# A change to a kernel

A Trainium2 kernel in raw Bass. Each change is traced through the code before it is run; then its result is given, and at the end why.

## The inputs

From the reference program:

~~~python
D_MODEL = 1024
BATCH = 1
SEQ = 1024
DEPTH = 1
GLA_HEADS = 4
GLA_KEY_DIM = D_MODEL // 2
GLA_VALUE_DIM = D_MODEL
GLA_HEAD_K = GLA_KEY_DIM // GLA_HEADS
GLA_HEAD_V = GLA_VALUE_DIM // GLA_HEADS
GATE_RANK = 16
GATE_NORMALIZER = 16.0
CHUNK = 64
POOL_GROUPS = 4
POOL_WIDTH = D_MODEL // 2
POOL_GROUP_W = POOL_WIDTH // POOL_GROUPS
POOL_OUT_GROUP_W = D_MODEL // POOL_GROUPS
POOL_WINDOWS = (2, 4, 8, 16)
N_BRANCHES = 2
D_FF = -(-8 * D_MODEL // (3 * 256)) * 256
IN_WIDTH = 2 * GLA_KEY_DIM + 2 * GLA_VALUE_DIM + 2 * GATE_RANK + POOL_WIDTH + N_BRANCHES * D_MODEL
EPS = 1e-6
ML_HEADS = 4
ML_QK = 64
ML_V = 128
ML_CONV = 4
ML_CHUNK = 64
MLA_HEADS = 8
MLA_NOPE = 64
MLA_ROPE = 32
MLA_V = 64
MLA_Q_RANK = 256
MLA_KV_RANK = 128
ROPE_THETA = 10000.0
Q_BLOCK = 128
D_FF_2 = 4 * D_MODEL
ML_WIDTH = ML_HEADS * ML_V
MLA_WIDTH = MLA_HEADS * MLA_V
MIX_WIDTH = ML_WIDTH + MLA_WIDTH
QK_COLS = 2 * ML_HEADS * ML_QK
GATE_COLS = 2 * ML_HEADS
_drawn_inputs = setup_inputs
def setup_inputs(seed=0):
    out = dict(first_inputs(seed))
    for name, value in second_inputs(seed + 1).items():
        if name != "x":
            out[name + "_2"] = value
    return out
def setup_inputs(seed=0):
    import zlib
    import numpy as np
    out = dict(_drawn_inputs(seed))
    spreads = {}
    factors = {'b_decay_fwd': 3.6,
     'b_decay_bwd': 3.493,
     'conv_b_2': 23.009,
     'q_norm_2': 6.955,
     'kv_norm_2': 4.3,
     'ml_head_norm_2': 8.0}
    for name, (base, spread) in spreads.items():
        noise = np.random.default_rng([zlib.crc32(name.encode()), seed]).standard_normal(out[name].shape)
        drawn = base * np.exp(spread * noise) if base else spread * noise
        out[name] = jnp.asarray(drawn.astype(out[name].dtype))
    for name, factor in factors.items():
        out[name] = (out[name] * factor).astype(out[name].dtype)
    return out
~~~

## The kernel

This version passes the check below. Parts that the changes do not touch are left out, as marked.

~~~python
import itertools
from contextlib import ExitStack
import concourse.bass as bass
from concourse import mybir
ALU = mybir.AluOpType
ACT = mybir.ActivationFunctionType
AX = mybir.AxisListType
F32 = mybir.dt.float32
F32R = mybir.dt.float32r
I32 = mybir.dt.int32
BF16 = mybir.dt.bfloat16
P = 128
D = 1024
T = 1024
KT = D // P
HALF = 512
EPS = 1e-6
# ... lines 18 to 21 left out
BIG = 3.0e38
# ... lines 23 to 39 left out
U_QKV = U_IN2 + N_IN2
U_WO2 = U_QKV + 16
# ... lines 42 to 92 left out
    for first, versions, at, free in ((0, (1, 2, 3), [order.index(r) for r in range(7)], 7),
                                      (P2, (4, 5, 6, 7), [5, 1, 2, 0, 4, 3, 6], 7)):
# ... lines 95 to 116 left out
class Step:
    def __init__(self, c, s=0, i=0):
        self.c, self.s, self.i = c, s, i
    def __add__(self, k):
        return Step(self.c + k, self.s, self.i)
    def times(self, m, plus=0):
        v = self.c * m + plus
        return self.i * (self.s * m) + v if self.s else v
    @property
    def par(self):
        return self.c % 2
    def nth(self, plus=0):
        v = self.c // 2 + 1 + plus
        return self.i * (self.s // 2) + v if self.s else v
    def landed(self):
        return self.i * (8 * self.s) + LANDED[self.c] if self.s else LANDED[self.c]
SEMS = ("p_norm pt_out w_hi w_split unit_done sq_done sq_added norm_sum norm_mean rstd_ready hi_ready lo_ready "
        "consts_ready vec_loaded vec_t xt_tr cols_ready xt_ev x_spilled gla_loaded "
        "qk_loaded v_loaded r_loaded wup_zero z_ready vt_ready sc_ready kdt_ready kv_ready "
        "o_ready o_sum o_stored z_log vtok_ready e_ready sc_fwd kdtok_ready osq_ready r_silu o_rstd o_hi "
        "rmask_ready z_min la_ready b_step dec_ready qk_weighted sc_tile state_step o_norm o_gate "
        "o_lo wpool_loaded u_loaded yb_ready gates_sig merged_hi pool_consts pool_step "
        "pooled_ready merged_lo yb_scaled merged_ready g_again h_times y_made fin_done "
        "mla_loaded latent_hi rope_sin kr_copied vh_tok p_ready mixa_hi ang_step "
        "latent_lo cs_moved lat_loaded side_sq lat_sum lat_mean lat_rstd lat_normed q_copied q_a q_rope rs_inv mixa_lo s_stat "
        "vh_t s_ready pt_ready pv_ready gates_loaded conv_loaded mv_loaded om_loaded "
        "f_log mq_stored  qk_back w_summed num_copied den_ready hsq_sum conv_silu mv_tok om_sig st_exp h_sq h_rstd mixm_hi ml_consts w_ready "
        "m_step g_step conv_step st_w h_step mixm_lo am_t mv_t st_ready ho_ready "
        "y_scaled x_added out_t out_ev x3_turned x3_out").split()
PAIRED = ("x_loaded o_back gab_loaded  r_stored stored unit_out w_landed x_back x1_spilled").split()
LATER = {"sw_sum": ("z_log", 24), "sw_hi": ("e_ready", 32), "sw_lo": ("state_step", 56),
         "s_product": ("kv_ready", 16), "s_first": ("kdtok_ready", 8), "s_post": ("qk_weighted", 32),
         "s_pre": ("b_step", 24), "b_hi": ("vtok_ready", 8), "b_lo": ("la_ready", 8), "t_made": ("dec_ready", 8),
# ... lines 150 to 156 stand in the diff
OPERANDS = (("r_loaded", 64), ("v_loaded", 64), ("qk_loaded", 128), ("o_stored", 96), ("u_loaded", 64),
            ("gla_loaded", 48), ("wpool_loaded", 16))
ROWS_LATER = (("conv_loaded", 16), ("mla_loaded", 32))
# ... lines 160 to 165 left out
def two_block_kernel(nc, A, out):
    ctx = ExitStack()
    def dram(name, shape):
        return nc.dram_tensor(name, shape, F32, kind="Internal").ap()
# ... lines 170 to 192 left out
    with ctx:
        def sb(name, shape, dt=F32, c=ctx):
            return c.enter_context(nc.sbuf_tensor(name, shape, dt))
        S = {n: ctx.enter_context(nc.semaphore(n)) for n in SEMS}
# ... lines 197 to 202 left out
        def count(name, *v):
            if name in ("op_landed", "x1_back"):
                return S[name][v[0]], (OPERANDS if name == "op_landed" else X1_BACK)[v[0]][1] + v[1]
            if len(v) == 2:
                return S[name][v[0]], LATER_PAIRED[name][1][v[0]] + v[1]
            return S[name], LATER[name][1] + v[0]
# ... lines 209 to 215 left out
        PS = [ctx.enter_context(nc.psum_tensor(f"ps{i}", [P, T], F32)) for i in range(4)]
        acc = sb("acc", [P, KT, T])
        raw = sb("w_raw", [P, 2, KT * P])
        whi = sb("w_hi_t", [P, 2, KT * P], F32R)
        wlo = sb("w_lo_t", [P, 2, KT * P], F32R)
# ... lines 221 to 223 left out
        ident = sb("ident", [P, P])
        ones = sb("ones", [P, P])
        maskb = sb("maskb", [P, P])
        negm = sb("negm", [P, P])
        cols = sb("cols", [P, NVEC])
        small = sb("small", [P, 64])
# ... lines 230 to 264 left out
        with ExitStack() as s:
            kT = sb("kT", [P, 8, T], F32, s)
            Vt = sb("Vt", [P, C, 8, 64], F32, s)
            x4 = sb("x4", [P, 4, T], F32, s)
# ... lines 269 to 280 left out
        def at(name, shape, kb, dt=F32):
            return nc.alloc_sbuf_tensor_at(name, shape, dt, offset=LEFT + int(kb * KB))
        LEFT = 16512
        R0 = 75.5
        ophi = [at(f"op_hi{r}", [P, 4, HALF], R0 + 16 * r, F32R) for r in range(8)]
        oplo = [at(f"op_lo{r}", [P, 4, HALF], R0 + 16 * r + 8, F32R) for r in range(8)]
        fresh = [at(f"op_raw{r}", [P, 4, HALF], R0 + 16 * r + 8) for r in range(8)]
        ophi3 = [at(f"op3_hi{r}", [P, 3, HALF], R0 + 16 * r, F32R) for r in range(8)]
        oplo3 = [at(f"op3_lo{r}", [P, 3, HALF], R0 + 16 * r + 6, F32R) for r in range(8)]
        fresh3 = [at(f"op3_raw{r}", [P, 3, HALF], R0 + 16 * r + 6) for r in range(8)]
        first_block = at("first_block", [P, 4, HALF], R0 + 112)
        s4_first, p6_first = at("sw_sum4", [P, 4 * P], R0 + 98), at("s_p6", [P, HALF], R0 + 112)
# ... lines 293 to 296 left out
        sums_at = {0: (68, R0 + 122, R0 + 120), 1: (R0 + 112, R0 + 114, R0 + 116),
                   P2: (R0 + 120, R0 + 122, R0 + 124), None: (64, 66, 68)}
        wsums_ = {q: [at(f"sw_sum{q}_{i}", [P, 4 * P], kb) for i, kb in enumerate(kbs)] for q, kbs in sums_at.items()}
        first_, u2a, u2b, u3_ = [at(f"s_{n}", [P, HALF], kb) for n, kb in
                                 (("p0", R0 + 128), ("u2", R0 + 130), ("u2_of_1", R0 + 118), ("u3", 70))]
# ... lines 302 to 304 left out
        sqa, sqb_, ssqA, ssqB = [at(n, [P, T], R0 + kb) for n, kb in
                                 (("sq_a", 32), ("sq_b", 36), ("sq_sum_a", 40), ("sq_sum_b", 28))]
        raw_in2, whi_in2, wlo_in2 = (at("w_raw_in2", [P, KT * P], R0 + 12), at("w_hi_in2", [P, KT * P], R0 + 60, F32R),
                                     at("w_lo_in2", [P, KT * P], R0 + 44, F32R))
        g1hi, g1lo = at("g1hi", [P, KT, T], R0 + 64, F32R), at("g1lo", [P, KT, T], R0 + 96, F32R)
        negg = emcol[:, 0:KT]
        sqe, ssqe = at("sq_end", [P, 2, T], R0), at("sq_sum_end", [P, T], R0 + 8)
# ... lines 312 to 317 stand in the diff
        O_ORDER = (0, 1, 2, 3, 4, 6, 7, 5)
        gq, gk, gv, gr = acc[:, 0, :], acc[:, 1, :], acc[:, 2:4, :], acc[:, 4:6, :]
        rmask, bm = acc[:, 6, :], acc[:, 7, :]
        lrT = ssq[0:32, :]
        block = ctx.enter_context(nc.Block())
        def load_unit(sp, u, src, nk=KT, parts=None):
            if u.c >= 2:
                sp.wait_ge(S["w_split"], u.times(1, -1))
            dst = raw[:, u.par, 0:nk * P].rearrange("p (k c) -> p k c", k=nk)
            for (a, b, s_) in parts or [(0, P, src)]:
                sp.dma_start(dst[:, :, a:b], s_).then_inc(S["w_landed"][u.par], 16)
        def head_unit(h, i):
            nk = 2 - i
            return Step(U_QKV + 2 * h + i), nk, slice(h % 4 * 2 * P, (h % 4 * 2 + nk) * P)
        def load_head(sp, h, i, parts):
            u, nk, s = head_unit(h, i)
            if h != 1:
                sp.wait_ge(S["w_split"], u.times(1, -3 if h else -1))
            dst = raw[:, u.par, s].rearrange("p (k c) -> p k c", k=nk)
            for (a, b, s_) in parts:
                sp.dma_start(dst[:, :, a:b], s_).then_inc(S[ODD_HEADS[i][0]] if h % 2 else S["w_landed"][u.par], 16)
        def split_head(pool, h, i):
            u, nk, s = head_unit(h, i)
            r, hi, lo = raw[:, u.par, s], whi[:, u.par, s], wlo[:, u.par, s]
# ... lines 342 to 344 left out
            else:
                pool.wait_ge(S["w_landed"][u.par], u.landed())
            if h in (0, 4):
                pool.wait_ge(S["unit_done"], u.times(1, -1))
            pool.tensor_tensor(hi, r, ones[:, 0:1].to_broadcast([P, nk * P]), ALU.mult).then_inc(S["w_hi"], 1)
            pool.wait_ge(S["w_hi"], u.times(1, 1))
            pool.tensor_tensor(lo, r, hi.bitcast(F32), ALU.subtract).then_inc(S["w_split"], 1)
# ... lines 352 to 354 left out
        def split_unit(pool, u, nk=KT, pieces=1):
            n = nk * P // pieces
            pool.wait_ge(S["w_landed"][u.par], u.landed())
            if u.c >= 2:
                pool.wait_ge(S["unit_done"], u.times(1, -1))
            cuts = [slice(i * n, (i + 1) * n) for i in range(pieces)]
            for s in cuts:
                ins = pool.tensor_tensor(whi[:, u.par, s], raw[:, u.par, s], ones[:, 0:1].to_broadcast([P, n]), ALU.mult)
            ins.then_inc(S["w_hi"], 1)
            pool.wait_ge(S["w_hi"], u.times(1, 1))
            for s in cuts:
                ins = pool.tensor_tensor(wlo[:, u.par, s], raw[:, u.par, s], whi[:, u.par, s].bitcast(F32), ALU.subtract)
            ins.then_inc(S["w_split"], 1)
        def split_hi(act, u):
            act.wait_ge(S["w_landed"][u.par], u.landed())
            act.wait_ge(S["unit_done"], u.times(1, -1))
            act.activation(whi[:, u.par, :], raw[:, u.par, :], ACT.Copy).then_inc(S["w_hi"], 1)
        def split_lo(pool, u):
            pool.wait_ge(S["w_hi"], u.times(1, 1))
            pool.tensor_tensor(wlo[:, u.par, :], raw[:, u.par, :], whi[:, u.par, :].bitcast(F32), ALU.subtract)\
                .then_inc(S["w_split"], 1)
        def mm_unit(pe, u, xhi, xlo, nk=KT, wait_k=None, pair=None, to=None, ks=None, w=None, begin=True, end=True,
                    halves=(0, 1), back=-1):
            pe.wait_ge(S["w_split"], u.times(1, 1))
# ... lines 379 to 395 left out
            if end:
                mm.then_inc(S["unit_done"], 1)
# ... lines 398 to 434 left out
        def norm_mean(dve, name, nk, ps=2):
# ... lines 436 to 440 left out
            dve.reciprocal(tok(0), tok(0)).then_inc(S["norm_mean"], 1)
# ... lines 442 to 448 left out
        def scale_hi(act, k, src, g, hi):
            act.activation(hi[:, k, :], src, ACT.Copy, scale=g).then_inc(S["hi_ready"], 1)
# ... lines 451 to 475 left out
        def store_dve(dve, u, first, before, pair=None):
            dve.wait_ge(S["unit_done"], u.times(1, 1))
# ... lines 478 to 493 left out
        def start_pool(pool):
            pool.memset(ident[:, :], 0.0).then_inc(S["consts_ready"], 1)
            pool.memset(ones[:, :], 1.0).then_inc(S["consts_ready"], 1)
            pool.memset(maskb[:, :], 1.0).then_inc(S["consts_ready"], 1)
            pool.memset(negm[:, :], 0.0).then_inc(S["consts_ready"], 1)
            pool.wait_ge(S["consts_ready"], 4)
            pool.affine_select(out=ident[:, :], in_=ident[:, :], compare_op=ALU.not_equal, fill=1.0, base=0,
                               pattern=[[-1, P]], channel_multiplier=1).then_inc(S["consts_ready"], 1)
            pool.affine_select(out=maskb[:, :], in_=maskb[:, :], compare_op=ALU.is_gt, fill=0.0, base=0,
                               pattern=[[-1, P]], channel_multiplier=1).then_inc(S["consts_ready"], 1)
            pool.affine_select(out=negm[:, :], in_=negm[:, :], compare_op=ALU.is_ge, fill=-BIG, base=0,
                               pattern=[[-1, P]], channel_multiplier=1).then_inc(S["consts_ready"], 1)
# ... lines 506 to 518 left out
        def start_pe(pe):
            pe.wait_ge(S["consts_ready"], N_CONST)
            for h in range(2):
                if h == 1:
                    pe.wait_ge(S["vec_loaded"], 16 * len(VEC_ROWS))
                    pe.transpose(PS[2][:, 0:NVEC], vrow[0:NVEC, :], ident[0:NVEC, 0:NVEC]).then_inc(S["vec_t"], 1)
                pe.wait_ge(S["x_loaded"][h], 16)
                for k in range(KT):
# ... lines 527 to 530 left out
                    for c in range(4):
                        tr = pe.transpose(bank[:, c * P:(c + 1) * P],
                                          xin[:, 4 * h + c, k * P:(k + 1) * P], ident[:, :])
                    tr.then_inc(S["xt_tr"], 1)
# ... lines 535 to 647 left out
        def gla_pe(pe):
# ... lines 649 to 659 left out
            def turn_v(h):
# ... lines 661 to 663 left out
                for half in range(2):
# ... lines 665 to 669 left out
                    for c in range(4):
                        for e in range(2):
                            tr = pe.transpose(PS[2 + half][:, c * 256 + e * P:c * 256 + (e + 1) * P],
                                              gv[:, e, (4 * half + c) * P:(4 * half + c + 1) * P], ident[:, :])
                    tr.then_inc(S["vt_ready"], 1)
# ... lines 675 to 686 left out
            def turn_k(h, d):
# ... lines 688 to 692 left out
                for c in range(C):
                    tr = pe.transpose(PS[2][:, c * P:(c + 1) * P], kd[:, c * P:(c + 1) * P], ident[:, :])
                tr.then_inc(S["kdt_ready"], 1)
# ... lines 696 to 718 left out
            def square_sum(h):
# ... lines 720 to 723 left out
                sum_tokens(pe, 3, [mn]).then_inc(S["o_sum"], 1)
            def spread_norm(h):
                pe.wait_ge(S["o_norm"], 4 * h + 4)
                spread_tokens(pe, 3, mn).then_inc(S["o_sum"], 1)
# ... lines 728 to 768 left out
        def gla_act(act):
# ... lines 770 to 774 left out
            def gate_log(h, d):
                n = 2 * h + d
                bias = col("b_decay_bwd" if d else "b_decay_fwd", h)
# ... lines 778 to 835 left out
        def gla_dve(dve):
# ... lines 837 to 868 left out
            for h in range(GH):
                for d in range(2):
# ... lines 871 to 920 left out
                    for i in range(C - 1):
# ... lines 922 to 926 left out
                        if i == 0:
                            ins = dve.tensor_copy(St[:, d, od[1], :], kv)
                        else:
                            dve.wait_ge(S["state_step"], (C - 1) * n + i)
                            ins = dve.scalar_tensor_tensor(
# ... lines 932 to 1039 left out
        def merge_dve(dve):
# ... lines 1041 to 1047 left out
            def pool(g):
# ... lines 1049 to 1066 left out
                for n, (t, count) in enumerate(edges):
                    ins = dve.scalar_tensor_tensor(out=pooled[:, t:t + 1], in0=pooled[:, t:t + 1],
# ... lines 1069 to 1169 left out
        def add_dve(dve, u, j, ps):
            dve.wait_ge(S["unit_done"], u.times(1, 1))
# ... lines 1172 to 1230 left out
        def t34_lo(dve, i, k):
            r, what = ((2, "T3"), (5, "T4"))[i]
            dve.wait_ge(*count("t_hi", 8 + 4 * i + k + 1))
            dve.wait_ge(*count("t_made", made(what, k)))
            dve.tensor_tensor(lo_of(0, r)[:, k, :], fresh_of(0, r)[:, k, :], hi_of(0, r)[:, k, :].bitcast(F32),
                              ALU.subtract).then_inc(S["t_lo"], 1)
        def t34_hi(act, i, k):
            r, what = ((2, "T3"), (5, "T4"))[i]
            act.wait_ge(*count("t_made", made(what, k)))
# ... lines 1240 to 1361 left out
        def gate_post(dve, p, what):
# ... lines 1363 to 1369 left out
            dve.wait_ge(*count("s_post", posted(p, what)))
# ... lines 1371 to 1375 left out
        def up_post(dve, p, what):
# ... lines 1377 to 1384 left out
            dve.wait_ge(*count("s_post", posted(p, what)))
# ... lines 1386 to 1393 left out
        def mean1_dve(dve):
# ... lines 1395 to 1398 left out
            dve.reciprocal(tok(0), tok(0)).then_inc(S["norm_mean"], 1)
# ... lines 1400 to 1480 left out
        def fin_hi(act, n):
# ... lines 1482 to 1484 left out
            act.activation(g1hi[:, k, :], acc[:, k, :], ACT.Copy, scale=gg[:, k:k + 1]).then_inc(S["hi_ready"], 1)
# ... lines 1486 to 1514 left out
        def in2_weights_pool(pool, i):
            u = Step(U_IN2 + i)
            if i == 0:
                pool.wait_ge(S["w_landed"][u.par], u.landed())
                pool.tensor_tensor(whi_in2[:, :], raw_in2[:, :], ones[:, 0:1].to_broadcast([P, KT * P]), ALU.mult)\
                    .then_inc(S["w_hi"], 1)
                pool.wait_ge(S["w_hi"], u.c + 1)
                pool.tensor_tensor(wlo_in2[:, :], raw_in2[:, :], whi_in2[:, :].bitcast(F32), ALU.subtract)\
                    .then_inc(S["w_split"], 1)
# ... lines 1524 to 1538 left out
        def fin_means(dve):
# ... lines 1540 to 1546 left out
            dve.reciprocal(tok(1), tok(1)).then_inc(S["fin_done"], 1)
# ... lines 1548 to 1563 left out
        def in2_sp(sp):
            for j, t in enumerate(IN2_ORDER):
                if j == 0:
                    sp.wait_ge(*count("s_product", done(LAST[3], 6)))
                    sp.dma_start(raw_in2[:, :].rearrange("p (k c) -> p k c", k=KT),
                                 w_in2[:, :, IN2_COLS[t]:IN2_COLS[t] + P]).then_inc(S["w_landed"][par(U_IN2)], 16)
# ... lines 1570 to 1593 left out
        def in2_pool(pool):
            for j in range(N_IN2):
                if j >= 2:
                    split_unit(pool, Step(U_IN2 + j))
# ... lines 1598 to 1603 stand in the diff
                if j == 0:
                    mm_unit(pe, Step(U_IN2), g1hi, g1lo, ks=FIN, w=(whi_in2, wlo_in2), wait_k=lambda k:
                            pe.wait_ge(S["lo_ready"], OPERAND["mix2"] + FIN.index(k) + 1))
# ... lines 1607 to 1611 left out
                if j == 8:
                    pe.wait_ge(S["g_step"], 3 * C - 1)
                    pe.wait_ge(S["rstd_ready"], NORM_AT["mix2"] + 1)
                    for w, row in enumerate((arow, mrow)):
                        for i in range(C):
                            tr = pe.transpose(PS[2][:, 32 * w + 4 * i:32 * w + 4 * i + 4],
                                              row[:, i * P:(i + 1) * P], ident[0:4, 0:4])
                    tr.then_inc(S["am_t"], 1)
# ... lines 1620 to 1698 left out
        RP = slice(64, 128)
# ... lines 1700 to 1727 left out
        def lat_means(dve):
            for i, n in enumerate((2, 1)):
# ... lines 1730 to 1733 left out
                dve.reciprocal(tok(i), tok(i)).then_inc(S["lat_mean"], 1)
# ... lines 1735 to 1745 left out
        def gates_sp(sp):
            sp.wait_ge(S["x_spilled"], 32)
            sp.wait_ge(S["stored"][U_IN2 % 2], stored2(0))
            sp.dma_start(CSQ.bitcast(I32), A["positions_2"].to_broadcast([64, T])).then_inc(S["mla_loaded"], 16)
# ... lines 1750 to 1761 left out
        def gates_act(act):
            act.wait_ge(S["gates_loaded"], 64)
            bf = small[0:4, 61:62]
            act.activation(lf, fz, ACT.Abs, bias=bf).then_inc(S["f_log"], 1)
            act.wait_ge(S["f_log"], 1)
            act.activation(lf, lf, ACT.Exp, scale=-1.0).then_inc(S["f_log"], 1)
            act.wait_ge(S["f_log"], 2)
            act.activation(lf, lf, ACT.Ln, bias=1.0).then_inc(S["f_log"], 1)
# ... lines 1770 to 1782 left out
        def rows_dve(dve, J):
            dve.wait_ge(S["m_step"], 5)
            s = slice(J * P, T)
            b = slice(J * P, (J + 1) * P)
# ... lines 1787 to 1796 left out
        def conv_dve(dve, t):
            dve.wait_ge(S["ml_consts"], 1)
# ... lines 1799 to 1807 left out
                                         scalar=col("conv_w_2", 4 * k + t), in1=cq[:, t, :],
                                         op0=ALU.mult, op1=ALU.add).then_inc(S["conv_step"], 1)
        ROT, VTH = x4[:, 0, :], x4[:, 3, :]
# ... lines 1811 to 1817 stand in the diff
            for h in range(8):
                q0 = h * 96
                load_head(sp, h, 0, [
# ... lines 1821 to 1823 left out
                if h == 2:
                    sp.wait_ge(S["unit_done"], U_QKV)
                    sp.wait_ge(S["ang_step"], 14)
                    sp.dma_start(kT[RO, :, :], KROPE.rearrange("p (o t) -> p o t", o=1).to_broadcast([32, 8, T]))\
                      .then_inc(S["kr_copied"], 16)
        def mla_pool(pool):
# ... lines 1830 to 1836 stand in the diff
            act.wait_ge(S["vh_t"], h + 1)
            act.activation(Vt[:, :, h, :], turned_values(h).rearrange("p (c e) -> p c e", c=C), ACT.Copy)\
               .then_inc(S["vh_tok"], 1)
        def mla_act(act):
            act.wait_ge(S["unit_done"], U_QKV)
            act.wait_ge(S["cs_moved"], 1)
            for h in range(8):
                uq, uk = Step(U_QKV + 2 * h), Step(U_QKV + 2 * h + 1)
                if h == 3:
                    act.wait_ge(S["mq_stored"], 64)
# ... lines 1847 to 1853 stand in the diff
                    act.wait_ge(S["vh_t"], h)
                act.activation(VTH[RP, :], PS[uk.par][RP, :], ACT.Copy).then_inc(S["unit_out"][uk.par], 1)
                if h:
                    vt_act(act, h - 1)
# ... lines 1858 to 1869 stand in the diff
                if n % 16 == 3 and n > 16:
                    mixa(act, 2 * (n // 16) - 1)
                if 50 <= n < 58 and n % 4 in (2, 3):
# ... lines 1873 to 1881 stand in the diff
            act.wait_ge(S["pt_ready"], n + 1)
# ... lines 1883 to 1888 stand in the diff
        def mixa(act, q):
            k, t, bank = half_of(q)
            act.wait_ge(S["pv_ready"], 8 * (q + 1))
# ... lines 1892 to 1897 left out
        def mla_dve(dve):
            dve.wait_ge(S["unit_done"], U_QKV)
# ... lines 1900 to 1902 left out
            for h in range(8):
                uq = Step(U_QKV + 2 * h)
                q = q_bank(h)
                dve.wait_ge(S["unit_done"], uq.times(1, 1))
                if h:
                    dve.wait_ge(S["q_rope"], h)
                if h == 7:
                    dve.wait_ge(S["kr_copied"], 16)
                dve.tensor_tensor(qT[RO, h, :], q[RO, :], ROT[RO, :], ALU.mult).then_inc(S["q_a"], 1)
                dve.wait_ge(S["q_copied"], h + 1)
                dve.tensor_tensor(x4[RO, 1, :], q[SW, :], ROT[SW, :], ALU.mult).then_inc(S["unit_out"][uq.par], 1)
# ... lines 1914 to 1937 stand in the diff
                    mixa_low(dve, 2 * (n // 16) - 1)
                if 54 <= n < 58:
# ... lines 1940 to 1946 stand in the diff
                pe.wait_ge(S["unit_out"][uk.par], uk.nth())
                if h > 1:
# ... lines 1949 to 1951 left out
                for c in range(C):
                    tr = pe.transpose(turned_values(h)[:, c * 64:(c + 1) * 64], VTH[RP, c * P:(c + 1) * P],
                                      ident[RP, RP])
                tr.then_inc(S["vh_t"], 1)
# ... lines 1956 to 1964 left out
            def scores(n):
                h, i = NQ[n]
                N = (i + 1) * P
# ... lines 1968 to 1974 stand in the diff
                                   kT[0:96, h, b:b + w], start=True, stop=True)
                mm.then_inc(S["s_ready"], 1)
            def turn(n):
                pe.wait_ge(S["p_norm"], n + 1)
# ... lines 1979 to 1985 stand in the diff
                if m == 0:
                    pe.wait_ge(S["vh_tok"], 8)
                if a and i in (0, 4):
                    pe.wait_ge(S["mixa_lo"], 2 * a - (1, 0)[i // 4])
                pe.wait_ge(S["pt_out"], 2 * m + 2)
                for j in range(i + 1):
                    for s in range(2):
                        mm = pe.matmul(PS[3][64 * s:64 * s + 64, i * P:(i + 1) * P], Vt[:, j, 2 * a + s, :],
                                       turned_p[(2 * m + s) % 4][:, j * P:(j + 1) * P], start=(j == 0), stop=(j == i))
                        if j == i:
                            mm.then_inc(S["pv_ready"], 1)
# ... lines 1997 to 2037 left out
        def head_hi(act, h, i):
            if i == 0:
                act.wait_ge(S["qk_back"], 64 * max(h + 1, 2))
            if h == 2:
                act.wait_ge(*count("qk_low", 4))
            act.activation((q_parts, k_high)[i][h], (head_q, head_k)[i][h], ACT.Copy)\
               .then_inc(count("qk_high", 0)[0], 1)
        def head_lo(dve, h, i):
# ... lines 2046 to 2051 left out
            ins = dve.scalar_tensor_tensor(out=lo, in0=x, scalar=1.0, in1=hi.bitcast(F32),
                                           op0=ALU.mult, op1=ALU.subtract)
            ins.then_inc(count("qk_low", 0)[0], 1)
        def mlstm_sp(sp):
# ... lines 2056 to 2061 left out
            for n in range(NS):
# ... lines 2063 to 2073 left out
                if n == 5:
                    sp.wait_ge(S["pv_ready"], 64)
# ... lines 2076 to 2110 left out
        def mask_dve(dve, n):
            J = n % C
# ... lines 2113 to 2117 left out
        def log_weight_act(act, n):
            h, J = n // C, n % C
            act.wait_ge(S["w_ready"], n + 1)
            act.activation(erow[n % ER][:, J * P:T], erow[n % ER][:, J * P:T], ACT.Exp,
                           bias=acol[:, 4 * J + h:4 * J + h + 1]).then_inc(S["st_exp"], 1)
# ... lines 2123 to 2150 left out
        def mlstm_pool(pool):
            def add(n):
                h, J = n // C, n % C
                pool.wait_ge(S["st_w"], n + 1)
                if n == 0:
                    pool.wait_ge(S["pv_ready"], 64)
# ... lines 2157 to 2167 left out
        def outputs(dve, h, first, last):
            den, em = column_sums(0), emcol[:, h:32:4].rearrange("p (c o) -> p c o", o=1)
            for step in range(first, last + 1):
                if step > 1:
                    dve.wait_ge(S["h_step"], HS * h + step - 1)
                if step == 1:
                    dve.wait_ge(S["den_ready"], 2 * h + 2)
                    ins = dve.scalar_tensor_tensor(out=tok(0), in0=den, scalar=-1.0, in1=em,
                                                   op0=ALU.mult, op1=ALU.max)
                if step == 2:
                    ins = dve.tensor_tensor(tok(0), den, tok(0), ALU.max)
                if step == 3:
                    ins = dve.reciprocal(tok(0), tok(0))
                if step == 4:
                    ins = dve.scalar_tensor_tensor(out=tok(1), in0=tok(0), scalar=1.0, in1=tok(0),
                                                   op0=ALU.mult, op1=ALU.mult)
                if step == 5:
                    dve.wait_ge(S["hsq_sum"], 3 * h + 2)
                    ins = dve.scalar_tensor_tensor(out=tok(2), in0=column_sums(1), scalar=1.0 / P, in1=tok(1),
                                                   op0=ALU.mult, op1=ALU.mult)
                if step == 6:
                    ins = dve.tensor_scalar(tok(2), tok(2), EPS, None, ALU.add)
                if step == 7:
                    ins = dve.reciprocal(tok(2), tok(2))
                if step == 8:
                    dve.wait_ge(S["h_rstd"], h + 1)
                    ins = dve.scalar_tensor_tensor(out=tok(0), in0=tok(0), scalar=1.0, in1=tok(2),
                                                   op0=ALU.mult, op1=ALU.mult)
                if step == 9:
                    ins = diagonal(dve, sqb, 0)
                if step == 10:
                    dve.wait_ge(S["num_copied"], 2 * h + 2)
                    dve.wait_ge(S["hsq_sum"], 3 * h + 3)
                    ins = dve.tensor_tensor(hn[h % 2], PS[3][:, :], hn[h % 2], ALU.mult)
                if step == 11:
                    dve.wait_ge(S["om_sig"], h + 1)
                    ins = dve.scalar_tensor_tensor(out=hn[h % 2], in0=hn[h % 2], scalar=col("ml_head_norm_2", h),
                                                   in1=omT[h % 2], op0=ALU.mult, op1=ALU.mult)
                ins.then_inc(S["h_step"], 1)
# ... lines 2207 to 2210 left out
        def mlstm_dve(dve):
            for n in range(NS):
                h, J = n // C, n % C
                s = slice(J * P, T)
                dve.wait_ge(S["st_exp"], n + 1)
                dve.wait_ge(S["st_ready"], n + 1)
                if n == 2:
                    dve.wait_ge(S["pv_ready"], 64)
# ... lines 2219 to 2238 left out
                    low_dve(dve, h - 1)
            outputs(dve, 3, 1, HS)
            low_dve(dve, 3)
# ... lines 2242 to 2248 stand in the diff
                pe.wait_ge(S["h_step"], HS * (h - 2) + 10)
            for c in range(C):
                tr = pe.transpose(turned_at(h)[:, c * P:(c + 1) * P], vTm[:, c * P:(c + 1) * P], ident[:, :])
            tr.then_inc(S["mv_t"], 1)
# ... lines 2253 to 2259 stand in the diff
                pe.wait_ge(S["mv_tok"], 1)
            if n >= 2:
                pe.wait_ge(S["st_w"], n - 1)
            b = slice(J * P, (J + 1) * P)
# ... lines 2264 to 2271 left out
        def sum_columns(pe, i, src, half):
            for c in range(4 * half, 4 * half + 4):
                mm = pe.matmul(column_sums(i)[:, c, :], src[:, c * P:(c + 1) * P], ones[:, 0:1], start=True, stop=True)
# ... lines 2275 to 2313 left out
        HT = (slice(0, HALF), slice(HALF, T))
# ... lines 2315 to 2335 left out
        def wo2_pe(pe):
            def late(k):
# ... lines 2338 to 2361 left out
            mm_unit(pe, first, m2hi, m2lo, ks=(4, 5, 6, 7, 0, 1, 2), wait_k=late, end=False)
# ... lines 2363 to 2365 left out
            for n in range(2, len(TILES2)):
                j, t = TILES2[n]
                mm_unit(pe, Step(U_WO2 + n), m2hi, m2lo, halves=(t,), wait_k=between[n] if n in between else None)
# ... lines 2369 to 2384 left out
        def half_spread(pe, t):
            pe.wait_ge(S["norm_mean"], 3 * (NORM_AT[PM[t]] + 1))
            pe.matmul(PS[2][:, HT[t]], ones[:, :], ssq[:, HT[t]], start=True, stop=True).then_inc(S["norm_sum"], 1)
# ... lines 2388 to 2396 left out
        def x3_turn(pe, t, n):
# ... lines 2398 to 2401 left out
            for c in range(4):
                a = t * HALF + c * P
                tr = pe.transpose(PS[3][:, m % 2 * HALF + c * P:m % 2 * HALF + (c + 1) * P],
                                  acc[:, XO[t][n], a:a + P], ident[:, :])
            tr.then_inc(S["x3_turned"], 1)
        def wo2_act(act):
            def tile(n):
                j, t = TILES2[n]
                u = Step(U_WO2 + n)
                act.wait_ge(S["unit_done"], u.times(1, 1))
# ... lines 2412 to 2488 left out
        def wo2_dve(dve):
# ... lines 2490 to 2495 left out
            def mean(t):
# ... lines 2497 to 2503 left out
                dve.reciprocal(tok(0)[:, c, :], tok(0)[:, c, :]).then_inc(S["norm_mean"], 1)
                dve.wait_ge(S["norm_mean"], 3 * n - 1)
                dve.tensor_tensor(by_tile(ssq[:, :])[:, c, :],
                                  ident[:, :].rearrange("p (o t) -> p o t", o=1).to_broadcast([P, 4, P]),
                                  tok(0)[:, c, :].to_broadcast([P, 4, P]), ALU.mult).then_inc(S["norm_mean"], 1)
# ... lines 2509 to 2534 left out
            def sum34(i, k):
                dve.wait_ge(*count2("t_made", 8))
                if i == 0:
                    ins = dve.tensor_tensor(t_of(2, k), first_block[:, k, :], t_of(1, k), ALU.subtract)
                else:
                    ins = dve.scalar_tensor_tensor(out=t_of(5, k), in0=acc[:, 4 + k, HT[0]], scalar=col(G3, 4 + k),
                                                   in1=t_of(1, k), op0=ALU.mult, op1=ALU.subtract)
                ins.then_inc(S["t_made"], 1)
# ... lines 2543 to 2627 left out
        def weight_sums(pool, p, which):
# ... lines 2629 to 2638 left out
            elif which == 2:
# ... lines 2640 to 2642 left out
                if p == 0:
                    pool.wait_ge(S["unit_done"], U_WO + KT)
# ... lines 2645 to 2653 left out
        def weight_hi(act, m):
# ... lines 2655 to 2663 left out
            if m in (0, 2):
                act.wait_ge(S["unit_done"], U_WO + KT - (1, None, 0)[m])
# ... lines 2666 to 2669 left out
            if M2 <= m < M2 + 2:
                act.wait_ge(S["unit_done"], U_END - 1 + m - M2)
# ... lines 2672 to 2889 left out
        def f2_sp(sp):
            x3_sp(sp, 0, 2)
            sp.wait_ge(S["w_split"], U_END)
            pair_weights(sp, P2)
            x3_sp(sp, 2, 6)
            sp.wait_ge(S["unit_done"], U_END)
# ... lines 2896 to 3031 left out
        def output_dve(dve, p):
# ... lines 3033 to 3038 left out
            def pre(tile, half, src, what):
                dve.wait_ge(*count("s_post", posted(p, what)))
# ... lines 3041 to 3131 left out
        def end_adds(dve, p):
            for i in range(2):
# ... lines 3134 to 3136 left out
                if m == POST:
                    ins = dve.tensor_copy(ssqe[:, :], sqe[:, m % 2, :])
                else:
                    ins = dve.tensor_tensor(ssqe[:, :], ssqe[:, :], sqe[:, m % 2, :], ALU.add)
                ins.then_inc(S["sq_added"], 1)
        def end_turn(pe, n):
# ... lines 3143 to 3148 left out
            for c in range(C):
                tr = pe.transpose(PS[n % 2][:, c * P:(c + 1) * P], src[:, c * P:(c + 1) * P], ident[:, :])
            tr.then_inc(S["out_t"], 1)
# ... lines 3152 to 3185 left out
        def end_turn_block(pe, i):
# ... lines 3187 to 3190 left out
            for c in range(4):
                tr = pe.transpose(PS[b][:, (4 * h + c) * P:(4 * h + c + 1) * P],
                                  block_gained(i)[:, c * P:(c + 1) * P], ident[:, :])
            tr.then_inc(S["out_t"], 1)
# ... lines 3195 to 3213 left out
        def end_scale(dve, h):
# ... lines 3215 to 3220 left out
            dve.reciprocal(s, s).then_inc(S["norm_mean"], 1)
# ... lines 3222 to 3256 left out
        def _(sp):
# ... lines 3258 to 3267 left out
            for j in range(2):
                load_unit(sp, Step(U_WO2 + j), w_out2[:, :, j * P:(j + 1) * P])
# ... lines 3270 to 3274 left out
        def _(pool):
# ... lines 3276 to 3278 left out
            mid_pool(pool)
            for j in range(2 * KT):
                split_unit(pool, Step(U_YA + j))
# ... lines 3282 to 3289 stand in the diff
            x3_pool(pool)
            f2_pool(pool)
        @block.scalar
# ... lines 3293 to 3361 left out
    shape, dtype = OUTS[0]
# ... lines 3363 to 3366 left out
~~~

## The check

Each version is built for the chip and then run in the instruction-level simulator with its race detector on. The run must end, and the outputs must be finite and agree with the reference within bounds. A version can fail by a data race, a semaphore race, a deadlock, NaN or inf, wrong values, a read of memory that it has not written, or a refusal by the build. The simulator fills memory that was never written with NaN and refuses most reads of bytes that still belong to an earlier tile. The race detector takes semaphore waits and drains, with what follows from them, as order. Queue order serves between TensorE's matmuls and transposes, except in the row-tile case below; on another engine it does not order a compute instruction's write after an earlier compute instruction's read, whatever the distance. It also counts as data races, when nothing orders them, two engines on one PSUM bank and 32-partition quadrant, reads included; two matmuls from different row tiles of one tiling mode into one bank and quadrant; and two Pool instructions in which different Q7 cores both read or both write the same 16 partitions, the cores being counted from each operand's start partition. A wait on an engine's compute instruction covers its earlier compute instructions. Most reads of SBUF or PSUM bytes last written under another tensor's name are refused, padding included.

## Change 1, to the kernel above

~~~diff
--- before.py
+++ after.py
@@ -150,7 +150,7 @@
          "t_hi": ("osq_ready", 8), "t_lo": ("z_min", 8), "h_floor": ("o_norm", 16), "h_square": ("gates_sig", 16),
          "h_mixed": ("o_gate", 16), "op_hi": ("o_hi", 8), "op_lo": ("o_lo", 8), "y_gained": ("sc_ready", 8),
          "out_row": ("kdt_ready", 8), "x3_squared": ("g_step", 24), "x3_summed": ("conv_step", 16), "qk_high": ("yb_ready", 8),
-         "qk_low": ("yb_scaled", 8), "s_masked": ("o_sum", 8),
+         "qk_low": ("yb_scaled", 8),
          "x3_last_spilled": ("mv_loaded", 64)}
 LATER_PAIRED = {"sw_landed": ("gab_loaded", (128, 128)), "hid_stored": ("o_back", (80, 16)),
                 "x3_back": ("x_loaded", (16, 16)), "x3_spilled": ("x1_spilled", (64, 64))}
@@ -312,6 +312,7 @@
         ytok = at("y_turned", [P, KT, C, P], R0 + 48)
         x3t = at("x_by_token", [P, C, T], R0 + 96)
         orow = at("out_rows", [P, 4, T], R0 + 80)
+        mask_row = at("mask_row", [P, T], R0 + 128)
         ylast = at("y_last", [P, 2, HALF], R0 + 16)
         o_tile = [kd[:, :], kdtok[:, :, :].rearrange("p c t -> p (c t)")]
         oback = [acc[:, a, :] for a in (0, 1, 2, 3, 6, 7)] + o_tile
@@ -1598,6 +1599,11 @@
                 if j == 2:
                     pool.wait_ge(S["unit_done"], U_IN2 + 2)
                     pool.memset(cb[:, :, 0:3], 0.0).then_inc(S["ml_consts"], 1)
+                    pool.memset(mask_row[:, :], 0.0).then_inc(S["ml_consts"], 1)
+                    pool.wait_ge(S["ml_consts"], 2)
+                    last = mask_row[:, T - P:T]
+                    pool.affine_select(out=last, in_=last, compare_op=ALU.is_ge, fill=-BIG, base=0,
+                                       pattern=[[-1, P]], channel_multiplier=1).then_inc(S["ml_consts"], 1)
         def in2_pe(pe):
             pe.wait_ge(*count("s_post", posted(P1_LAST - 1, "12")))
             for j in range(N_IN2):
@@ -1811,7 +1817,7 @@
         QK_SCALE = 96.0 ** -0.5
         qT = acc
         NQ = [(2 * a + s, i) for a in range(4) for i in range(C) for s in range(2)]
-        turned_p = [x4[:, 2, :], x4[:, 3, :]] + [at(f"p_turned{n}", [P, T], kb)[:, :] for n, kb in ((2, 107.5), (3, 111.5))]
+        turned_p = [at(f"p_turned{n}", [P, T], kb)[:, :] for n, kb in enumerate((75.03125, 107.5, 79.03125, 111.5))]
         def q_bank(h):
             return PS[h % 2 * 2]
         def mla_sp(sp):
@@ -1830,7 +1836,27 @@
             for h in range(8):
                 for i in range(2):
                     split_head(pool, h, i)
-            pool.wait_ge(S["pv_ready"], 16)
+            for n, (h, i) in enumerate(NQ):
+                N = (i + 1) * P
+                pool.wait_ge(S["rs_inv"], n + 1)
+                pool.tensor_scalar(x4[:, n % 4, 0:N], x4[:, n % 4, 0:N], sm(n, 2), None, ALU.mult)\
+                    .then_inc(S["p_norm"], 1)
+                if 16 <= n < 48 and n % 2:
+                    wo2_piece(pool, (n - 16) // 2)
+        def wo2_piece(pool, p):
+            u, i = Step(U_WO2 + p // 8), p % 8
+            s = slice(i % 4 * 2 * P, i % 4 * 2 * P + 2 * P)
+            if i == 0:
+                pool.wait_ge(S["w_landed"][u.par], u.landed())
+                pool.wait_ge(S["unit_done"], u.times(1, -1))
+            if i == 4:
+                pool.wait_ge(S["w_hi"], u.times(1, 1))
+            if i < 4:
+                ins = pool.tensor_tensor(whi[:, u.par, s], raw[:, u.par, s], ones[:, 0:1].to_broadcast([P, 2 * P]), ALU.mult)
+            else:
+                ins = pool.tensor_tensor(wlo[:, u.par, s], raw[:, u.par, s], whi[:, u.par, s].bitcast(F32), ALU.subtract)
+            if i % 4 == 3:
+                ins.then_inc(S[("w_hi", "w_split")[i // 4]], 1)
         def turned_values(h):
             return PS[3][:, h % 2 * HALF:h % 2 * HALF + HALF]
         def vt_act(act, h):
@@ -1847,7 +1873,7 @@
                 act.wait_ge(S["unit_done"], uq.times(1, 1))
                 act.activation(qT[NOPE, h, :], q_bank(h)[NOPE, :], ACT.Copy).then_inc(S["q_copied"], 1)
                 if h == 7:
-                    act.activation(small[:, 44:45], ones[:, 0:1], ACT.Exp)
+                    act.activation(small[:, 52:53], ones[:, 0:1], ACT.Exp)
                 act.wait_ge(S["unit_done"], uk.times(1, 1))
                 act.activation(kT[NOPE, h, :], PS[uk.par][NOPE, :], ACT.Copy)
                 if h:
@@ -1858,12 +1884,10 @@
             vt_act(act, 7)
             for n, (h, i) in enumerate(NQ):
                 N = (i + 1) * P
-                act.wait_ge(S["s_stat"], 2 * n + 2)
-                if n >= 2:
-                    act.wait_ge(S["pt_ready"], n - 1)
-                act.activation(x4[:, n % 2, 0:N], PS[n % 2][:, 0:N], ACT.Exp, bias=sm(n, 1), scale=QK_SCALE,
-                               accum_out=sm(n, 2)).then_inc(S["p_ready"], 1)
-                if n:
+                act.wait_ge(S["s_stat"], n + 1)
+                act.activation(x4[:, n % 4, 0:N], x4[:, n % 4, 0:N], ACT.Exp, bias=sm(n, 0), scale=-1.0,
+                               accum_out=sm(n, 1)).then_inc(S["p_ready"], 1)
+                if n and n % 2 == 0:
                     pt_copy(act, n - 1)
                 if n % 16 == 11:
                     mixa(act, 2 * (n // 16))
@@ -1873,9 +1897,8 @@
                     head_hi(act, (n - 50) // 4, n % 2)
                 if n >= 58 and n < 62:
                     log_weight_act(act, n - 58)
-            pt_copy(act, 63)
         def sm(n, what):
-            c = 40 + 5 * (n % 2) + what
+            c = 40 + 3 * (n % 4) + what
             return small[:, c:c + 1]
         def pt_copy(act, n):
             N = (NQ[n][1] + 1) * P
@@ -1883,6 +1906,12 @@
             if n >= 4:
                 act.wait_ge(S["pv_ready"], n - 3)
             act.activation(turned_p[n % 4][:, 0:N], PS[2][:, 0:N], ACT.Copy).then_inc(S["pt_out"], 1)
+        def pt_copy_dve(dve, n):
+            N = (NQ[n][1] + 1) * P
+            dve.wait_ge(S["pt_ready"], n + 1)
+            if n >= 4:
+                dve.wait_ge(S["pv_ready"], n - 3)
+            dve.tensor_copy(turned_p[n % 4][:, 0:N], PS[2][:, 0:N]).then_inc(S["pt_out"], 1)
         def half_of(q):
             t = slice(q % 2 * HALF, q % 2 * HALF + HALF)
             return 4 + q // 2, t, PS[3][:, t]
@@ -1914,24 +1943,22 @@
                 dve.wait_ge(S["unit_out"][uq.par], uq.nth())
                 dve.wait_ge(S["q_a"], h + 1)
                 dve.tensor_tensor(qT[RO, h, :], qT[RO, h, :], x4[RO, 1, :], ALU.add).then_inc(S["q_rope"], 1)
-            def normalise(n):
-                N = (NQ[n][1] + 1) * P
-                dve.wait_ge(S["p_ready"], n + 1)
-                dve.reciprocal(sm(n, 3), sm(n, 2)).then_inc(S["rs_inv"], 1)
-                dve.wait_ge(S["rs_inv"], n + 1)
-                dve.tensor_scalar(x4[:, n % 2, 0:N], x4[:, n % 2, 0:N], sm(n, 3), None, ALU.mult)\
-                   .then_inc(S["p_norm"], 1)
+            dve.wait_ge(S["ml_consts"], 3)
+            dve.wait_ge(S["q_rope"], 8)
             for n, (h, i) in enumerate(NQ):
                 N = (i + 1) * P
                 dve.wait_ge(S["s_ready"], n + 1)
-                late = PS[n % 2][:, N - P:N]
-                dve.tensor_tensor(late, late, negm[:, :], ALU.add).then_inc(S["s_masked"], 1)
-                dve.wait_ge(*count("s_masked", n + 1))
-                dve.tensor_reduce(sm(n, 0), PS[n % 2][:, 0:N], AX.X, ALU.max).then_inc(S["s_stat"], 1)
-                dve.wait_ge(S["s_stat"], 2 * n + 1)
-                dve.tensor_scalar(sm(n, 1), sm(n, 0), -QK_SCALE, None, ALU.mult).then_inc(S["s_stat"], 1)
+                if n == 3:
+                    dve.wait_ge(S["vh_t"], 8)
+                if n >= 4:
+                    dve.wait_ge(S["pt_ready"], n - 3)
+                dve.tensor_tensor_reduce(x4[:, n % 4, 0:N], PS[n % 2][:, 0:N], mask_row[:, T - N:T], -QK_SCALE, BIG,
+                                         ALU.add, ALU.min, sm(n, 0)).then_inc(S["s_stat"], 1)
                 if n:
-                    normalise(n - 1)
+                    dve.wait_ge(S["p_ready"], n)
+                    dve.reciprocal(sm(n - 1, 2), sm(n - 1, 1)).then_inc(S["rs_inv"], 1)
+                if n >= 2 and n % 2 == 0:
+                    pt_copy_dve(dve, n - 2)
                 if n % 16 == 12:
                     mixa_low(dve, 2 * (n // 16))
                 if n % 16 == 4 and n > 16:
@@ -1940,7 +1967,10 @@
                     mask_dve(dve, n - 54)
                 if 52 <= n < 60 and n % 4 in (0, 1):
                     head_lo(dve, (n - 52) // 4, n % 2)
-            normalise(63)
+            dve.wait_ge(S["p_ready"], 64)
+            dve.reciprocal(sm(63, 2), sm(63, 1)).then_inc(S["rs_inv"], 1)
+            pt_copy_dve(dve, 62)
+            pt_copy_dve(dve, 63)
         def mla_pe(pe):
             def turn_values(h):
                 uk = Step(U_QKV + 2 * h + 1)
@@ -1968,7 +1998,7 @@
                 if i == 0:
                     pe.wait_ge(S["q_rope"], h + 1)
                 if n >= 2:
-                    pe.wait_ge(S["p_ready"], n - 1)
+                    pe.wait_ge(S["s_stat"], n - 1)
                 for b in range(0, N, HALF):
                     w = min(HALF, N - b)
                     mm = pe.matmul(PS[n % 2][:, b:b + w], qT[0:96, h, i * P:(i + 1) * P],
@@ -1979,7 +2009,7 @@
                 if n:
                     pe.wait_ge(S["pt_out"], n)
                 for j in range(NQ[n][1] + 1):
-                    tr = pe.transpose(PS[2][:, j * P:(j + 1) * P], x4[:, n % 2, j * P:(j + 1) * P], ident[:, :])
+                    tr = pe.transpose(PS[2][:, j * P:(j + 1) * P], x4[:, n % 4, j * P:(j + 1) * P], ident[:, :])
                 tr.then_inc(S["pt_ready"], 1)
             def values(m):
                 a, i = m // C, m % C
@@ -2242,7 +2272,7 @@
         def turn_v(pe, h):
             pe.wait_ge(S["mv_loaded"], 16 * (h + 1))
             if h == 0:
-                pe.wait_ge(S["p_ready"], 64)
+                pe.wait_ge(S["s_stat"], 64)
             if h == 1:
                 pe.wait_ge(S["mixa_lo"], 8)
             if h >= 2:
@@ -2253,7 +2283,7 @@
         def weight_scores(pe, n):
             h, J = n // C, n % C
             if n == 0:
-                pe.wait_ge(S["p_ready"], 63)
+                pe.wait_ge(S["s_stat"], 63)
             if J == 0:
                 pe.wait_ge(*count("qk_low", 2 * h + 2))
             if n == 1:
@@ -3282,8 +3312,6 @@
             f1_pool(pool)
             in2_pool(pool)
             mla_pool(pool)
-            for j in range(2):
-                split_unit(pool, Step(U_WO2 + j), pieces=4)
             mlstm_pool(pool)
             for n in range(2, len(TILES2)):
                 split_lo(pool, Step(U_WO2 + n))
~~~

### Trace

1. The hunks in order.
- `s_masked` (an offset on `o_sum`) goes.
- `mask_row`, `[P, T]` at R0+128, is added.
- Pool writes it in `in2_pool` at j == 2, with `ml_consts` rising to 3.
- `turned_p` becomes four buffers at 75.03125, 107.5, 79.03125 and 111.5 KB.
- `mla_pool` gains 64 normalisations on `x4[:, n % 4]` and sixteen `wo2_piece` calls.
- The warm-up Exp moves to small column 52.
- The ACT Exp works in place on x4.
- `sm` takes columns 40 to 51.
- `pt_out` gets increments from ACT and DVE.
- DVE gets one `tensor_tensor_reduce` per n.
- PE score and mLSTM waits move from `p_ready` to `s_stat`.
- The two late `split_unit` calls go.

2. Space of `mask_row`: 16512 + 203.5 × 1024 = 224,896; plus 4096 gives 228,992. The partition has 229,376 bytes, so it fits by 384. `g1lo` and `x3t` end at R0+128. `s_p0` and `s_u2` lie on the same bytes; f1 uses them before this, and the memset follows `unit_done` U_IN2+2. The full list of live tensors there, and around 75.03 to 83.03 KB, is left out. Each new name is written before its reads: `p_turned0` by the DVE copy, `p_turned1` by the ACT copy.

3. Mask values. The memset zeroes the row, Pool waits for `ml_consts` 2, and the select fills -BIG above the diagonal in columns 896 to 1023. For i = 0, N = 128 and `mask_row[:, 896:1024]` is the triangle. For i = 7 the whole row is used and the triangle meets the last block. `conv_dve` waits for 1, which the first Pool increment, from the `cb` memset, meets; the second comes from the same engine after it. DVE waits for 3 before the loop. All these operands start at partition 0, so the Q7 cores keep their own partitions.

4. Arithmetic. x4 receives -q(s + mask), the minimum seeded with BIG is -q·max, and Exp with scale -1 and that bias gives exp(q·s - q·max). A masked entry is about +3.06e37 before Exp and gives 0. No overflow: 3e38 is below the fp32 maximum, and the product shrinks. The reduction has one PSUM input and one SBUF input, which the Trainium skill's PSUM page allows (at most one tensor input from PSUM). That the instruction scales before reducing follows the order of its arguments; the Trainium skill does not say.

5. x4 slots at first use. Slot 0 is ROT and slot 1 the rotary scratch: DVE waits for `q_rope` 8, which covers both. Slot 3 is VTH, read by PE transposes: `vh_t` 8 is waited for at n == 3. Slot 2 was already rewritten as a turned buffer in the old loop; DVE has waited for `kr_copied`, and its `s_ready` wait carries PE's earlier waits on ACT. Slot reuse at n = 4: `pt_ready` 1 means transpose 0 finished, which itself waited for `p_norm` 1. At n = 63, `pt_ready` 60 covers 59.

6. Does `sm` collide over four slots? At n = 4, column 0 of the slot was read by Exp 0, and DVE waited for `p_ready` 1 at n = 1. Column 1 is rewritten by Exp 4 after `s_stat` 5, and reciprocal 0 stands before that reduction on DVE. Column 2 is rewritten at DVE trip 5, after `pt_ready` 1, hence after Pool's multiply 0. The largest index is 40 + 9 + 2 = 51 and the warm-up uses 52; the printed `bf` is column 61. Any other users of columns 49 to 52 would be in left-out lines.

7. In-place chain for n: reduction, `s_stat` n+1, Exp, `p_ready` n+1, reciprocal, `rs_inv` n+1, Pool multiply, `p_norm` n+1, transpose. Every link is a wait on the exact count. Pool's read of the ACT result follows transitively through DVE.

8. Can `pt_out` be met by the wrong engine? ACT at even n from 2 to 62 copies 1, 3, ..., 61; DVE copies 0, 2, ..., 60 in the loop, then 62 and 63. Copy m waits for `pt_ready` m+1, and transpose m waited for `pt_out` m. So increment m+1 cannot start before increment m: one serial chain, 64 increments. The same chain keeps PS[2] to one engine at a time. Reuse of a turned buffer waits for `pv_ready` n-3, e.g. copy 4 on 1, given by the s = 0 matmul. Buffer 3 changes from ACT (59) to DVE (63), ordered by `pv_ready` 60.

9. Deadlock. DVE trip 6 ends on `pt_ready` 5, transpose 4. That needs `p_norm` 5 (reciprocal 4 at DVE trip 5) and `pt_out` 4 (copy 3, ACT trip 4). ACT trip 6 waits for `pt_ready` 6, which needs reciprocal 5 and copy 4, both on DVE trip 6 in that order. Neither needs Exp 7. Pool needs only `rs_inv`. At the end, reciprocal 63 precedes copies 62 and 63, and copy 61 is in ACT trip 62. PE's interleaving is left out, but `scores` n needs only `s_stat` n-1, issued before DVE's copy wait. `mixa` 0 at trip 11 needs `pv_ready` 8, copies 0 to 7, all issued by trip 8.

10. PSUM score banks. `scores` n rewrites PS[n % 2] after `s_stat` n-1, reduction n-2; Exp no longer reads PSUM. mLSTM: `s_stat` 63 covers reduction 62 on PS[0], and `s_stat` 64 covers reduction 63 on PS[1]. PS[2] at the end is covered by PE's wait for `pt_out` 64 in values(31).

11. `wo2_piece`: odd n 17 to 47 give p = 0 to 15, two units. Four 256-column hi pieces cover 1024; `w_hi` rises on i = 3, i = 4 waits for it, `w_split` rises on i = 7. `unit_done` waits of U_WO2-1 and U_WO2 equal those of `split_unit`. The load waits only for head splits that precede the loop; what SP does just before it is left out.

12. Removed waits. ACT's `pt_ready` n-1 before Exp also guarded later side work at trips 50 to 61. At even n, copy n-1 now waits for `pt_ready` n before it; at odd n the copy of the trip before gives n-1. DVE's even trips give n-1 and odd trips n-2. No weaker than before. Pool's `pv_ready` 16 guarded only the weight split, which has its own waits; `mlstm_pool` still waits for `pv_ready` 64.

13. The riskiest new access is the shared `pt_out` with copies from two engines out of PS[2]; `pe.wait_ge(S["pt_out"], n)` before each transpose closes it. What remains open is placement against left-out tensors. No printed line leads to a failure, so the forecast is a pass.

Verdict before the run: it passes the check (chance of passing: 77 in 100).

### Result

The version passed the check. It also gave the right result on a Trainium2 chip.

## Why change 1 passed

A near version failed with a data race:

~~~text
RaceCondition: Single-core race (core 0)
WRITE(x4) without proper synchronization with prior op READ(x4) which is DVE instruction #1039, but this WRITE is only synchronized with DVE instructions through #1038.
Prior Instruction I-21575 : DVE TensorTensor wait:S[q_a]>=8 out=[dt.float32@acc_set+531456:[[8192, 32], [1, 1024]]] in=[dt.float32@acc_set+531456:[[8192, 32], [1, 1024]], dt.float32@x4_set+263168:[[4096, 32], [1, 1024]]] op=AluOpType.add  update:S[q_rope]++1
[cut]
~~~

From that version to this one:

~~~diff
--- before.py
+++ after.py
@@ -1945,4 +1945,5 @@
                 dve.tensor_tensor(qT[RO, h, :], qT[RO, h, :], x4[RO, 1, :], ALU.add).then_inc(S["q_rope"], 1)
             dve.wait_ge(S["ml_consts"], 3)
+            dve.wait_ge(S["q_rope"], 8)
             for n, (h, i) in enumerate(NQ):
                 N = (i + 1) * P
~~~

The delicate place is the first write of each `x4` slot in the new DVE loop. In the passing kernel before the change, the first `x4` write in that loop was ACT's Exp after `act.wait_ge(S["s_stat"], 2 * n + 2)`. That wait is on a later DVE instruction, so it covered the rotary adds. Now DVE writes first, through `tensor_tensor_reduce`.

The near version lacks only `dve.wait_ge(S["q_rope"], 8)`. Its message names the eighth add, #1039, reading `x4_set+263168`: 64 × 4096 + 1024, which is slot 1 from partition 64. The writer is not named. It is likely the n = 1 reduction: PE's own `q_rope` wait before `s_ready` 2 is for 2 (h = 1, i = 0), not 8, and the n = 1 `p_ready` wait comes after that write. The `unit_out` wait reaches only the multiply, #1038.

The deciding rule is the check's: outside TensorE, queue order does not order a compute instruction's write after an earlier compute instruction's read. The message confirms it. With the line present, all eight adds are complete before any reduction. Slot 3's first write is held by `vh_t` 8, slot reuse from n = 4 by `pt_ready` n-3, and the copies by the `pt_out` chain with `pv_ready` n-3. What orders the first write of slot 2 at n = 2 rests partly on left-out lines.

The trace in hindsight. The forecast was right. Step 5 decided it, naming `q_rope` 8 as what covers slots 0 and 1.
Step 9 has two false phrases. "Pool needs only `rs_inv`": `wo2_piece` also waits on `w_landed`, `unit_done` and `w_hi`. "`scores` n needs only `s_stat` n-1": at i = 0 it also waits for `q_rope` h + 1, met before the loop.
Step 12: "No weaker than before" is false for ACT's side work at odd trips. The old loop ran `pt_copy(act, n - 1)`, with its wait for `pt_ready` n, before that work on every trip; now an odd trip has only `pt_ready` n-1 from the trip before.
Step 13: "before each transpose" is false for n = 0, since the wait stands under `if n:`.
Steps 2, 6, 9, 11 and 12 lean on left-out lines, as does slot 2 in step 5. Step 4 guessed the order of scale and reduction. The simulator pass and the right chip result settle that arithmetic for these inputs; the simulator pass settles the placement doubts for the check.

To carry over. When a change makes an engine other than TensorE the first writer of a buffer it read earlier itself, look for a semaphore wait or an explicit drain that covers the last of those reads, since under this check queue order does not cover it.
